# A change to a kernel

A Trainium2 kernel in raw Bass. Each change is traced through the code before it is run; then its result is given, and at the end why.

## The inputs

From the reference program:

~~~python
D_MODEL = 1024
BATCH = 1
SEQ = 256
DEPTH = 1
DEC_BATCH = 1
DEC_SEQ = 4096
PAST_LEN = 512
GRID_W = 64
D_MIX = 1024
W_GRP = 256
HEAD_DIM = 64
N_HEADS_A = W_GRP // HEAD_DIM
WIN_H = 8
WIN_W = 16
CONV_W = 3
N_FOURIER = 4
N_HEADS_D = 4
DK = 64
DV = 64
GATE_RANK = 16
GLA_TAU = 16.0
CHUNK = 64
RMS_EPS = 1e-6
N_IN = 14 * W_GRP + 2 * GATE_RANK
kernel_name = 'hybrid_dit_na_conv_fnet_gla_step'
_drawn_inputs = setup_inputs
def setup_inputs(seed: int = 0) -> dict:
    key = jax.random.key(seed)
    ks = jax.random.split(key, 24)
    nrm = lambda kk, shape, s: jax.random.normal(kk, shape, jnp.float32) * s
    return {
        'x_prompt': nrm(ks[0], (BATCH, SEQ, D_MODEL), 1.0),
        'x_sample': nrm(ks[1], (DEC_BATCH, DEC_SEQ, D_MODEL), 1.0),
        'cache_k': nrm(ks[2], (DEC_BATCH, DEPTH, N_HEADS_A, PAST_LEN, HEAD_DIM), 1.0),
        'cache_v': nrm(ks[3], (DEC_BATCH, DEPTH, N_HEADS_A, PAST_LEN, HEAD_DIM), 1.0),
        'state_gla': nrm(ks[4], (DEC_BATCH, DEPTH, 2, N_HEADS_D, DK, DV), 0.5),
        'c': nrm(ks[5], (DEC_BATCH, D_MODEL), 1.0),
        'c_ctx': nrm(ks[6], (D_MODEL,), 1.0),
        'norm_g': 1.0 + nrm(ks[7], (DEPTH, D_MODEL), 0.02),
        'w_mod': nrm(ks[8], (DEPTH, D_MODEL, 3 * D_MODEL), 0.5 * D_MODEL ** -0.5),
        'b_mod': nrm(ks[9], (DEPTH, 3 * D_MODEL), 0.02),
        'w_in': nrm(ks[10], (DEPTH, D_MODEL, N_IN), D_MODEL ** -0.5),
        'q_norm_g': 1.0 + nrm(ks[11], (DEPTH, HEAD_DIM), 0.02),
        'k_norm_g': 1.0 + nrm(ks[12], (DEPTH, HEAD_DIM), 0.02),
        'rpb': nrm(ks[13], (DEPTH, N_HEADS_A, 2 * WIN_H - 1, 2 * WIN_W - 1), 0.1),
        'conv_w': nrm(ks[14], (DEPTH, CONV_W, W_GRP), CONV_W ** -0.5),
        'gla_up_f': nrm(ks[15], (DEPTH, GATE_RANK, W_GRP), GATE_RANK ** -0.5),
        'gla_bias_f': nrm(ks[16], (DEPTH, W_GRP), 0.1),
        'gla_up_b': nrm(ks[17], (DEPTH, GATE_RANK, W_GRP), GATE_RANK ** -0.5),
        'gla_bias_b': nrm(ks[18], (DEPTH, W_GRP), 0.1),
        'gla_norm_g': 1.0 + nrm(ks[19], (DEPTH, DV), 0.02),
        'w_out': nrm(ks[20], (DEPTH, D_MIX, D_MODEL), D_MIX ** -0.5),
    }
def setup_inputs(seed=0):
    import zlib
    import numpy as np
    out = dict(_drawn_inputs(seed))
    spreads = {}
    factors = {'cache_k': 8.0,
     'cache_v': 8.0,
     'state_gla': 8.0,
     'q_norm_g': 8.0,
     'k_norm_g': 3.13,
     'rpb': 8.0,
     'gla_norm_g': 8.0}
    for name, (base, spread) in spreads.items():
        noise = np.random.default_rng([zlib.crc32(name.encode()), seed]).standard_normal(out[name].shape)
        drawn = base * np.exp(spread * noise) if base else spread * noise
        out[name] = __import__('jax').numpy.asarray(drawn.astype(out[name].dtype))
    for name, factor in factors.items():
        out[name] = (out[name] * factor).astype(out[name].dtype)
    return out
~~~

## The kernel

This version passes the check below. Parts that the changes do not touch are left out, as marked.

~~~python
from contextlib import ExitStack, contextmanager
import numpy as np
import concourse.bass as bass
from concourse import mybir
F32 = mybir.dt.float32
F32R = mybir.dt.float32r
ACT = mybir.ActivationFunctionType
ALU = mybir.AluOpType
AX = mybir.AxisListType
P = 128
DM = 1024
K8 = DM // P
N_PROMPT = 256
N_GRID = 4096
N_TOK = N_GRID + N_PROMPT
GRID_W = 64
ROWS = N_GRID // GRID_W
PAST = 512
W_GRP = 256
HD = 64
NH = 4
WIN_H = 8
WIN_W = 16
RANK = 16
# ... lines 25 to 29 left out
QA, KA, VA, GA, BB, CB, HB, GB, UC, GC, QD, KD, VD, GD, AF = (W_GRP * n for n in range(15))
P1_V, P1_G, P1_GD, P1_W = 0, 256, 512, 768
R_V, R_G, R_GD, R_VD, R_W = 512, 768, 1024, 1280, 1536
SCAN_W = 1040
QB_R, QB_C, WIN_KR, WIN_KC = 8, 16, 15, 32
# ... lines 35 to 40 stand in the diff
@contextmanager
def stage(nc):
    with ExitStack() as ctx:
        sems = []
        def sem(name):
            sems.append(nc.alloc_semaphore(name=name))
            return sems[-1]
# ... lines 48 to 51 left out
def ahead(eng, *values):
    for v in values:
        if not isinstance(v, int):
            eng.compute_val(v)
def kind(t):
    return int(isinstance(t, int) and t >= N_GRID // P)
def tile_pairs(eng, apart=2):
# ... lines 59 to 72 left out
def modulation_stage(nc, io, keep, begun):
    with stage(nc) as (ctx, new_sem):
        sb = lambda name, shape, dt=F32: ctx.enter_context(nc.sbuf_tensor("m_" + name, shape, dt))
        sem = lambda name: new_sem("m_" + name)
        SLOTS = 4
        BLOCKS = 3 * DM // 512
# ... lines 79 to 91 left out
        ps_m = [ctx.enter_context(nc.psum_tensor(f"m_ps{n}", [P, 512], F32)) for n in range(BLOCKS)]
        small_in, idn, silu_c, c_mm, c_sb, rows_mm, rows_sb, scaled, out_done = (
            sem(n) for n in ("small_in", "idn", "silu_c", "c_mm", "c_sb", "rows_mm", "rows_sb", "scaled", "out_done"))
        w_in = [sem(f"w_in{n}") for n in range(SLOTS)]
# ... lines 96 to 99 left out
        block = ctx.enter_context(nc.Block())
# ... lines 101 to 199 left out
        last = pe.matmul(out, left_lo(k), right_hi(k), start=False, stop=(k == K8 - 1))
    return last
def weight_pieces(blocks):
    out, at, group = [], 0, 0
# ... lines 204 to 211 left out
def token_tiles(eng, first, apart):
    grid = N_GRID // P
    for t in range(first):
        yield t, t % 2, 0
    with eng.Fori(first // 2, (grid - apart) // 2) as n:
        for s in range(2):
            yield n * 2 + s, s, 0
# ... lines 219 to 231 stand in the diff
        ps = lambda name, shape: ctx.enter_context(nc.psum_tensor(pre + name, shape, F32))
        sem = lambda name: new_sem(pre + name)
        if which == 0:
            w_a = sb("w_a", [P, K8, 4 * RANK], F32R)
        kept = width - 2 * RANK if which == 0 else width
        w_hi = sb("w_hi", [P, K8, kept], F32R)
        w_lo = sb("w_lo", [P, K8, kept], F32R)
        def halves(k, nk, wd, a0):
            if wd == 2 * RANK:
                return w_a[:, k:k + nk, 0:wd], w_a[:, k:k + nk, wd:2 * wd]
            at = a0 - 2 * RANK if kept < width and a0 >= 1024 else a0
# ... lines 243 to 250 left out
        ps_m = [ps(f"ps_m{g}", [P, 512]) for g in range(G)]
# ... lines 252 to 255 left out
        w_in = [sem(f"w_in{s}") for s in range(4)]
# ... lines 257 to 261 left out
        if which == 0:
            rows = begun["rows"]
            w_raw = begun["w_raw"]
# ... lines 265 to 282 left out
            ps_g = ps("ps_g", [P, 4, P])
# ... lines 284 to 290 left out
        else:
            w_raw = [sb(f"w_raw{s}", [P, 1024]) for s in range(4)]
            rows = [sb(f"rows{s}", [P, 3, W_GRP]) for s in range(2)]
# ... lines 294 to 313 stand in the diff
        eps = sb("eps", [P, 9])
        block = ctx.enter_context(nc.Block())
        FIRST = 2
        SENDS = 9 * 16
# ... lines 318 to 323 stand in the diff
            apart, at = ((512, 1024), (520, 512))[d]
            to = io["scan"][d, bass.ds(t, 1)].rearrange("a k n -> (a k) n")
            for h in range(2):
                half = slice(h * HD, h * HD + HD)
                eng.dma_start(to[:, 0:2 * apart].rearrange("k (x n) -> k x n", x=2)[:, :, h * 2 * P:(h + 1) * 2 * P],
                              turned[half, 2 * d:2 * d + 2, :]).then_inc(gla_sent, 16)
                eng.dma_start(to[:, at + 4 * h:at + 4 * h + 4], dec[half, d, :]).then_inc(gla_sent, 16)
# ... lines 331 to 334 left out
        def _(sp):
            def load_rows(t, s, j):
                sp.dma_start(xr[s][:, :], token_rows(io, "x_columns" if which else "x_sample", "x_prompt", t, j)).then_inc(xr_in[s], 16)
            def load_turned(t, s, j):
                src = io["x_prompt_t"][t - N_GRID // P:t - N_GRID // P + 1] if j else io["x_columns_t" if which else "x_sample_t"][bass.ds(t, 1)]
                sp.dma_start(xt[s][:, :, :], src.rearrange("a p k t -> (a p) k t")).then_inc(xt_in[s], 16)
# ... lines 341 to 343 left out
            for n, (k, nk, c0, wd, a0, _) in enumerate(pieces):
                if begun and n < 4:
                    continue
# ... lines 347 to 352 stand in the diff
                             io["w_in"][0, k * P:(k + nk) * P, c0:c0 + wd].rearrange("(k p) n -> p k n", p=P)).then_inc(w_in[n % 4], 16)
                if n == 4:
                    sp.wait_ge(sq_done, 1)
# ... lines 356 to 361 left out
                send_direction(sp, t, 0)
                send_direction(sp, t, 1)
                send_keys(sp, t)
# ... lines 365 to 372 stand in the diff
                keys = slice(row_base(b) * GRID_W, (row_base(b) + WIN_KR) * GRID_W)
                for to, name, p, at in (("q_hi", "qk_hi", 0, queries), ("q_lo", "qk_lo", 0, queries), ("k_hi", "qk_hi", 2, keys), ("k_lo", "qk_lo", 2, keys)):
                    sp.dma_start(early[to][:, :, :].bitcast(F32), io[name][p:p + 2, :, at].rearrange("p k t -> k p t")).then_inc(early_in, 16)
            for t, s, j in token_tiles(sp, FIRST, 4):
                if early and isinstance(t, int) and t == 1:
                    load_early()
                tok = t * P
# ... lines 380 to 386 stand in the diff
                    load_rows(t + 3, 1 - s, kind(t + 3))
                if more(t, 2):
                    sp.wait_ge(lo_done, t + 1)
                    load_turned(t + 2, s, kind(t + 2))
                if which == 0:
# ... lines 392 to 400 left out
                    if j:
                        sp.wait_ge(qk_ready, t + 1)
                        for name, c0 in (("new_cache_k", W_GRP), ("new_cache_v", R_V)):
                            sp.dma_start(io[name][0, 0, :, tok - N_GRID:tok - N_GRID + P, :].rearrange("h s d -> s h d"),
                                         rows[s][:, c0:c0 + W_GRP].rearrange("s (h d) -> s h d", h=NH)).then_inc(cache_out, 16)
                    sp.wait_ge(qkl_sb, t + 2)
                    sp.dma_start(io["qk_lo"][:, :, bass.ds(tok, P)].rearrange("b p t -> p b t"), qkl[:, :, :].bitcast(F32)).then_inc(t_sent[1], 16)
                else:
# ... lines 409 to 416 stand in the diff
                    if j:
                        sp.dma_start(io["conv_u"][tok + SKIP[j]:tok + SKIP[j] + P, :], rows[s][:, 0, :]).then_inc(rows_sent[s], 16)
                        sp.dma_start(io["gates_bc"][tok:tok + P, :], gates).then_inc(rows_sent[s], 16)
                    else:
                        columns = lambda a: a.rearrange("(a b) c -> b a c", b=GRID_W)[bass.ds(2 * t, 2)]
                        sp.dma_start(columns(io["conv_u"][SKIP[j]:SKIP[j] + N_GRID, :]), rows[s][:, 0, :]).then_inc(rows_sent[s], 16)
                        sp.dma_start(columns(io["gates_bc"][0:N_GRID, :]), gates).then_inc(rows_sent[s], 16)
            if which == 0:
# ... lines 425 to 430 left out
                    sp.wait_ge(t_sent[s], 16 * (LAST + 2))
                    sp.wait_ge(rows_sent[s], 16 + 48 * (LAST // 2 + 1))
# ... lines 433 to 439 stand in the diff
                sp.wait_ge(early_in, 4 * 16)
        @block.gpsimd
        def _(pool):
            pool.memset(half_pow[:, :], -0.5).then_inc(consts, 1)
            pool.memset(eps[:, 0:1], DM * EPS).then_inc(consts, 1)
# ... lines 445 to 452 left out
            else:
# ... lines 454 to 459 left out
                for d, (w, b) in enumerate((("gla_up_f", "gla_bias_f"), ("gla_up_b", "gla_bias_b"))):
                    for part in range(2):
                        at = (2 * part + d) * RANK
# ... lines 463 to 472 left out
                pool.tensor_tensor(diag[s][:, :], keep["ident"][:, :], rstd[s][:, :].broadcast_to([P, P]), ALU.mult).then_inc(diag_done, 1)
# ... lines 474 to 491 left out
            for t, s, j in token_tiles(pool, FIRST, 2):
# ... lines 493 to 496 left out
                if which == 0:
# ... lines 498 to 503 left out
                    pool.tensor_tensor(la[:, :, :], la[:, :, :], cum[:, :, :], ALU.subtract).then_inc(la_done, 1)
                    rests(t)
            if which == 0:
                keys(LAST)
        @block.scalar
        def _(act):
            if which == 0:
# ... lines 511 to 526 stand in the diff
                    act.wait_ge(ve_done, t - 1)
                act.activation(xr[s][:, :], xr[s][:, :], ACT.Square, accum_out=ss[s][:, :]).then_inc(sq_done, 1)
            def high(t, s):
                act.wait_ge(mm, t * G + G)
                act.wait_ge(shifted, t + 1)
                act.activation(h_hi[s][:, :, :], xt[s][:, :, :], ACT.Copy).then_inc(hi_done, 1)
# ... lines 533 to 553 left out
            def keep_keys(t):
# ... lines 555 to 557 left out
                act.activation(ke_rows, ps_g[:, :, :].rearrange("p a b -> p (a b)"), ACT.Copy).then_inc(ke_sb, 1)
            square(0, 0)
            for n, (k, nk, c0, wd, a0, _) in enumerate(pieces):
                if n == 3:
# ... lines 562 to 567 stand in the diff
            act.wait_ge(w_lo_done, len(pieces))
            for t, s, j in token_tiles(act, FIRST, 2):
# ... lines 570 to 572 left out
                if which == 0:
# ... lines 574 to 596 left out
                    act.activation(dq[:, :, :].rearrange("k a c -> k (a c)"), ps_g[:, :, :].rearrange("p a b -> p (a b)"), ACT.Copy).then_inc(dq_sb, 1)
                    decays(t)
# ... lines 599 to 623 stand in the diff
                act.wait_ge(ki_done, LAST + 1)
                send_direction(act, LAST, 1)
# ... lines 626 to 628 left out
        @block.tensor
        def _(pe):
# ... lines 631 to 636 left out
            def turn_keys(t):
                pe.wait_ge(ke_done, 2 * t + 2)
                pe.wait_ge(dq_sb, t + 1)
                for b in range(4):
# ... lines 641 to 659 stand in the diff
                def group(g):
# ... lines 661 to 667 stand in the diff
                    if which == 0 and g == G_A:
                        if not first:
                            pe.wait_ge(abs_done, t)
                            pe.wait_ge(neg_done, t)
                    else:
                        pe.wait_ge(bank_free[g], t + 1)
                    if b - a < P:
                        for k in range(K8 - 1):
                            pe.matmul(ps_m[g][0:4 * RANK, 0:P], w_a[:, k, :], h_hi[s][:, k, :], start=(k == 0), stop=False)
                        for k in range(K8):
                            pe.matmul(ps_m[g][0:2 * RANK, 0:P], w_a[:, k, 0:2 * RANK], h_lo[s][:, k, :], start=False, stop=False)
                        pe.matmul(ps_m[g][0:4 * RANK, 0:P], w_a[:, K8 - 1, :], h_hi[s][:, K8 - 1, :], start=False, stop=True).then_inc(mm, 1)
                        return
                    if kept < width and g > G_A:
                        a, b = a - 2 * RANK, b - 2 * RANK
                    product(pe, ps_m[g][:, 0:b - a], lambda k: h_hi[s][:, k, :], lambda k: h_lo[s][:, k, :],
                            lambda k: w_hi[:, k, a:b], lambda k: w_lo[:, k, a:b], split_yet if first else None).then_inc(mm, 1)
# ... lines 685 to 688 left out
                if which == 0:
# ... lines 690 to 704 left out
                    if not first:
                        group(G_VD)
                    pe.wait_ge(bank_free[G_QKD], t + 2)
                    if not first:
                        pe.wait_ge(ke_sb, t)
                    for b in range(4):
# ... lines 711 to 731 stand in the diff
        def _(dve):
            for s in range(2):
                dve.sem_inc(rows_sent[s], 16)
            if begun:
                for s in range(2):
                    dve.sem_inc(xr_in[s], 16)
# ... lines 738 to 764 left out
            norm(0, 0, 0)
            for n, (k, nk, c0, wd, a0, _) in enumerate(pieces):
# ... lines 767 to 772 stand in the diff
            if which == 0:
                dve.wait_ge(small_in, 32)
                dve.tensor_scalar(gqk[:, NH * HD:(NH + 1) * HD], gqk[:, NH * HD:(NH + 1) * HD], HD ** 0.5, None,
                                  ALU.mult).then_inc(gqk_set, 1)
                dve.wait_ge(gqk_set, 1)
                for h in range(1, NH):
# ... lines 779 to 782 left out
            for t, s, j in token_tiles(dve, FIRST, 2):
                if which == 0:
# ... lines 785 to 809 left out
                    dve.tensor_tensor_scan(cum[:, 0, :], reset[:, :], la[:, 0, :], 0.0, ALU.mult, ALU.add)
                    dve.tensor_tensor_scan(cum[:, 1, ::-1], reset[:, :], la[:, 1, ::-1], 0.0, ALU.mult, ALU.add).then_inc(cum_done, 1)
                    dve.wait_ge(qkt_sb, t + 2)
                    dve.wait_ge(t_sent[1], t * 16 + 16)
                    dve.tensor_tensor(qkl[:, :, :], ps_q[:, :, :], qkt[:, :, :], ALU.subtract).then_inc(qkl_sb, 1)
                else:
# ... lines 816 to 823 stand in the diff
                    dve.tensor_tensor(rows[s][:, 0, :], ps_m[1][:, W_GRP:512], h_b[:, :], ALU.mult).then_inc(bank_free[1], 1)
            if which == 0:
                queries(LAST)
def query_tiles(eng):
    block = lambda jb: 7 if jb == 0 else jb - 1
# ... lines 829 to 841 left out
def attention_scan_stage(nc, io, keep, early, fourier):
    PT = N_PROMPT // P
    CC = PAST // P
    C = P // 2
    WIN_P = 4 * P
    DIRS = range(2)
    STEPS = N_TOK // P
    GRID_T = N_GRID // P
    BLOCKS = ROWS // QB_R
    BQ = QB_R * GRID_W
    BK = WIN_KR * GRID_W
    LAST_STEP = STEPS - 1
    with stage(nc) as (ctx, new_sem):
        sb = lambda name, shape, dt=F32: ctx.enter_context(nc.sbuf_tensor("a_" + name, shape, dt))
        sem = lambda name: new_sem("a_" + name)
        two = lambda name, shape, dt=F32: [sb(f"{name}{s}", shape, dt) for s in range(2)]
        psum = lambda name: ctx.enter_context(nc.psum_tensor("a_" + name, [P, 512], F32))
# ... lines 859 to 881 left out
        ps_w = [psum(f"ps_w{n}") for n in range(2)]
# ... lines 883 to 885 left out
        ps_g = psum("ps_g")
# ... lines 887 to 900 left out
        fourier_in = sem("fourier_in")
        block = ctx.enter_context(nc.Block())
# ... lines 903 to 925 left out
        def _(sp):
# ... lines 927 to 955 left out
            def load_bias(e, b):
                for q in range(QB_R):
                    r = b * QB_R + q
                    first = min(max(r - WIN_H // 2, 0), ROWS - WIN_H)
                    at = (first - row_base(b)) * WIN_KC
# ... lines 961 to 973 left out
            for tile in query_tiles(sp):
# ... lines 975 to 1004 left out
                if b is None:
                    sp.dma_start(io["ya"][i * P:(i + 1) * P, :], o_sb[c % 2][:, :]).then_inc(o_sent[c % 2], 16)
                else:
                    sp.dma_start(io["ya"][bass.ds(b * BQ, BQ), :].rearrange("(r x) n -> r x n", x=GRID_W)[:, c * QB_C:(c + 1) * QB_C, :],
                                 o_sb[c % 2][:, :]).then_inc(o_sent[c % 2], 16)
                if not isinstance(i, int) or i:
                    sp.wait_ge(od_done, i)
# ... lines 1012 to 1019 stand in the diff
            for d in DIRS:
                sp.dma_start(io["od"][d, bass.ds(tile_of(d, LAST_STEP) * P, P), :], od_sb[LAST_STEP % 2][:, d, :]).then_inc(od_sent[LAST_STEP % 2], 16)
            sp.wait_ge(new_done, STEPS + 1)
            for d in DIRS:
                sp.dma_start(io["new_state_gla"][0, 0, d].rearrange("h k v -> k h v"), s_at[here(d), :].rearrange("k (h v) -> k h v", h=NH)).then_inc(st_out, 16)
# ... lines 1025 to 1277 left out
        def _(dve):
# ... lines 1279 to 1315 left out
            first = (0, 0, BLOCKS - 1, 0, 0)
# ... lines 1317 to 1343 left out
def fourier_stage(nc, io, keep, early):
    GROUPS = 8
    BANKS = 6
    SLOTS = 4
# ... lines 1348 to 1426 stand in the diff
    with stage(nc) as (ctx, new_sem):
        sb = lambda name, shape, dt=F32: ctx.enter_context(nc.sbuf_tensor("o_" + name, shape, dt))
        sem = lambda name: new_sem("o_" + name)
        two = lambda name, shape, dt=F32: [sb(f"{name}{s}", shape, dt) for s in range(2)]
        w_hi = sb("w_hi", [P, K8, DM], F32R)
        w_lo = sb("w_lo", [P, K8, DM], F32R)
# ... lines 1433 to 1440 left out
        ya = two("ya", [P, W_GRP])
        g_ad = two("g_ad", [P, 2, W_GRP])
        gbc = two("gbc", [P, 2, W_GRP])
        yc = two("yc", [P, W_GRP])
        od = two("od", [P, 2, W_GRP])
# ... lines 1446 to 1461 left out
        ps_y = [[ctx.enter_context(nc.psum_tensor(f"o_ps_y{s}{h}", [P, 512], F32)) for h in range(2)] for s in range(2)]
        w_in = [sem(f"w_in{s}") for s in range(4)]
        w_hi_done, w_lo_done, small_in, taps_in, gn_in, gn_done, pow_set = (
            sem(n) for n in ("w_hi_done", "w_lo_done", "small_in", "taps_in", "gn_in", "gn_done", "pow_set"))
# ... lines 1466 to 1471 left out
        sent = [sem(f"sent{s}") for s in range(2)]
        block = ctx.enter_context(nc.Block())
        @block.sync
        def _(sp):
            def load_mix(t, s):
                j = kind(t)
                tok = t * P
# ... lines 1479 to 1656 left out
def build(nc, io):
    with ExitStack() as ctx:
        sb = lambda name, shape: ctx.enter_context(nc.sbuf_tensor(name, shape, F32))
        keep = {"ident": sb("ident", [P, P]), "mod": sb("mod", [P, 2, K8, 2])}
        with ExitStack() as inner:
# ... lines 1662 to 1664 left out
            begun["w_raw"] = [begin(f"w_raw{s}", [P, 1024]) for s in range(2)] + [begun["rows"][s][:, 0:1024] for s in range(2)]
            modulation_stage(nc, io, keep, begun)
            projection_stage(nc, io, keep, 0, begun)
        with ExitStack() as inner:
            first = lambda name, cols: inner.enter_context(nc.sbuf_tensor(name, [P, 2, cols], F32R))
            early = {"k_hi": first("k_hi0", WIN_KR * GRID_W), "k_lo": first("k_lo0", WIN_KR * GRID_W),
# ... lines 1671 to 1677 stand in the diff
def dft_tables():
# ... lines 1679 to 1696 stand in the diff
OUTPUTS = [("y_prompt", (1, N_PROMPT, DM)), ("y_sample", (1, N_GRID, DM)), ("new_cache_k", (1, 1, NH, N_PROMPT, HD)),
# ... lines 1698 to 1705 stand in the diff
    nc = bacc.Bacc("TRN2", target_bir_lowering=False, num_devices=1)
    arrays, io = {}, {}
    for name in NAMES:
        arrays["in_" + name] = np.ascontiguousarray(inputs[name])
    for name in ("x_sample", "x_prompt"):
        tiles = inputs[name][0].reshape(-1, P, K8, P).transpose(0, 3, 2, 1)
        arrays["in_" + name + "_t"] = np.ascontiguousarray(tiles)
# ... lines 1713 to 1718 stand in the diff
    for name, a in arrays.items():
        io[name[3:]] = nc.dram_tensor(name, a.shape, F32, kind="ExternalInput").ap()
    for name, shape in OUTPUTS:
        io[name] = nc.dram_tensor("out_" + name, shape, F32, kind="ExternalOutput").ap()
    for name, shape in SCRATCH:
        io[name] = nc.dram_tensor("s_" + name, shape, F32, kind="Internal").ap()
# ... lines 1725 to 1727 left out
~~~

## The check

Each version is built for the chip and then run in the instruction-level simulator with its race detector on. The run must end, and the outputs must be finite and agree with the reference within bounds. A version can fail by a data race, a semaphore race, a deadlock, NaN or inf, wrong values, a read of memory that it has not written, or a refusal by the build. The simulator fills memory that was never written with NaN and refuses most reads of bytes that still belong to an earlier tile.

## Change 1, to the kernel above

~~~diff
--- before.py
+++ after.py
@@ -35,6 +35,9 @@
 COL_BASE = (0, 8, 24, 32)
 COL_TYPE = (0, 1, 1, 2)
 N_WIN = WIN_KR * WIN_KC
+CH = 64
+N_COS, N_SIN = 33, 31
+K1 = 33
 def row_base(b):
     return min(max(b * QB_R - WIN_H // 2, 0), ROWS - WIN_KR)
 SKIP = (1, 2)
@@ -219,13 +222,18 @@
     for t in range(grid - apart, LAST + 1):
         yield t, t % 2, kind(t)
 PASS_BLOCKS = [[(QA, 1024), (AF, 2 * RANK), (QD, 1024)], [(UC, 512), (BB, 1024)]]
+def waves(a, kind):
+    v = a.rearrange("p (f c) -> p f c", c=CH)
+    return v[:, :, N_COS:] if kind else v[:, :, :N_COS]
 def projection_stage(nc, io, keep, which, begun=None, early=None):
     blocks = PASS_BLOCKS[which]
     pieces = weight_pieces(blocks)
+    if which == 1:
+        pieces[:4] = [(None, 0, 0, 0, 0, 0)] * 2 + [(k, 4, GC, W_GRP, W_GRP, 0) for k in (0, 4)]
     width = sum(n for _, n in blocks)
     G = pieces[-1][5] + 1
     G_QK, G_V, G_A, G_QKD, G_VD = range(5)
-    starts = [min(p[4] for p in pieces if p[5] == g) for g in range(G)] + [width]
+    starts = [0 if which == 1 and g == 0 else min(p[4] for p in pieces if p[5] == g) for g in range(G)] + [width]
     with stage(nc) as (ctx, new_sem):
         pre = f"p{which}_"
         sb = lambda name, shape, dt=F32: ctx.enter_context(nc.sbuf_tensor(pre + name, shape, dt))
@@ -294,20 +302,17 @@
             zero = sb("zero", [1, W_GRP])
             silu_g = sb("silu_g", [P, W_GRP])
             h_b = sb("h_b", [P, W_GRP])
-            u_tok = sb("u_tok", [P, W_GRP])
-            u_t = sb("u_t", [P, 2, P])
-            dft = sb("dft", [P, 2 * P])
-            g_sb = [sb(f"g_sb{s}", [P, 2, W_GRP]) for s in range(2)]
-            ps_u = ps("ps_u", [P, 2, P])
-            ps_g = ps("ps_g", [P, 2, 2, P])
-            table = sb("table", [P, 2, P])
+            basis = sb("basis", [P, CH])
+            g_sb = [sb(f"g_sb{s}", [P, W_GRP]) for s in range(2)]
+            table = sb("table", [P, 2, 2 * K1])
             y_sb = [sb(f"y_sb{s}", [P, 2, W_GRP]) for s in range(2)]
-            ps_y = [ps(f"ps_y{z}", [P, W_GRP]) for z in range(2)]
+            ps_u = [ps(f"ps_u{z}", [P, 4, 2, CH]) for z in range(2)]
+            ps_y = [ps(f"ps_y{z}", [P, 512]) for z in range(2)]
+            ps_w = [ps_u, [y[:, :].rearrange("p (k f c) -> p k f c", k=4, f=2) for y in ps_y]]
             y_mm, y_done = sem("y_mm"), sem("y_done")
             y_sent = [sem(f"y_sent{s}") for s in range(2)]
             g_sent = sem("g_sent")
-            u_done, u_mm, u_sb, dft_mm, dft_sb, hg_done, rows_done, zero_out = (
-                sem(n) for n in ("u_done", "u_mm", "u_sb", "dft_mm", "dft_sb", "hg_done", "rows_done", "zero_out"))
+            wu_mm, g_done, zero_out = (sem(n) for n in ("wu_mm", "g_done", "zero_out"))
             early_in = sem("early_in")
         ss, ve, rstd = ([sb(f"{n}{s}", [P, 1]) for s in range(2)] for n in ("ss", "ve", "rstd"))
         half_pow = sb("half_pow", [P, 8])
@@ -318,6 +323,8 @@
         def mm_at(t, n):
             return t * G + n + 1 + 2 * G
         GRID_T = N_GRID // P
+        def basis_part(w, n, z):
+            return w[:, 4 * n:4 * n + 4, 0:W_GRP].rearrange("p k (f e c) -> p k f e c", e=2, c=CH)[:, :, :, z, :]
         def more(t, n):
             return not (isinstance(t, int) and t + n > LAST)
         def send_direction(eng, t, d):
@@ -347,6 +354,11 @@
                 if n == 4 and not begun:
                     load_rows(1, 1, 0)
                     load_turned(1, 1, 0)
+                if k is None:
+                    sp.dma_start(w_raw[n][:, :], io["w_u_t"][n]).then_inc(w_in[n], 16)
+                    continue
+                if n == 4 and which == 1:
+                    sp.wait_ge(wu_mm, 2)
                 if n >= 4:
                     sp.wait_ge(w_lo_done, n - 3)
                 sp.dma_start(w_raw[n % 4][:, 0:nk * wd].rearrange("p (k n) -> p k n", k=nk),
@@ -365,8 +377,7 @@
             def send_columns(t, s):
                 sp.wait_ge(y_done, t + 1)
                 for r in range(2):
-                    for z in range(2):
-                        sp.dma_start(io["y1"][:, r, bass.ds(2 * t, 2)][:, z], y_sb[s][64 * r:64 * r + 64, z, :]).then_inc(y_sent[s], 16)
+                    sp.dma_start(io["y1"][r, bass.ds(2 * t, 2)].rearrange("z k c -> k z c"), y_sb[s][K1 * r:K1 * r + K1, :, :]).then_inc(y_sent[s], 16)
             def load_early():
                 b = ROWS // QB_R - 1
                 queries = slice(b * QB_R * GRID_W, (b + 1) * QB_R * GRID_W)
@@ -380,7 +391,7 @@
                 if which == 0:
                     ahead(sp, (t - 1) * P * (2 * W_GRP * 4), (t - 1) * (HD * SCAN_W * 4), tok * (2 * W_GRP * 4))
                 if which == 1:
-                    ahead(sp, t - 1, (t - 1) * (2 * 8 * W_GRP * 4), t * (2 * W_GRP * 4), t * (4 * W_GRP * 4))
+                    ahead(sp, t - 1, (t - 1) * (2 * K1 * W_GRP * 4), t * (2 * W_GRP * 4), t * (4 * W_GRP * 4))
                 ahead(sp, t + 1, t + 2, tok * 4, tok * (P1_W * 4), tok * (4 * W_GRP), (t + 3) * (P * DM * 4), (t + 2) * (P * DM * 4))
                 if more(t, 3):
                     sp.wait_ge(sq_done, t + 2)
@@ -409,8 +420,8 @@
                     if not (isinstance(t, int) and (t == 0 or t > GRID_T)):
                         send_columns(t - 1, 1 - s)
                     if j:
-                        sp.wait_ge(dft_sb, t + 2)
-                        sp.dma_start(io["g"][:, tok - N_GRID:tok - N_GRID + P, :].rearrange("r t c -> t r c"), g_sb[s][:, :, :]).then_inc(g_sent, 16)
+                        sp.wait_ge(g_done, t + 1)
+                        sp.dma_start(io["g"][tok - N_GRID:tok - N_GRID + P, :], g_sb[s][:, :]).then_inc(g_sent, 16)
                     sp.wait_ge(bank_free[0], t + 2)
                     sp.wait_ge(bank_free[1], t + 2)
                     gates = rows[s][:, 1:3, :].rearrange("t a c -> t (a c)")
@@ -433,7 +444,7 @@
                 sp.wait_ge(cache_out, 64)
             else:
                 for s in range(2):
-                    sp.wait_ge(y_sent[s], 64 * (GRID_T // 2))
+                    sp.wait_ge(y_sent[s], 32 * (GRID_T // 2))
                     sp.wait_ge(rows_sent[s], 16 + 32 * (LAST // 2 + 1))
                 sp.wait_ge(g_sent, 32)
                 sp.wait_ge(zero_out, 48)
@@ -511,16 +522,14 @@
                 act.dma_start(gqk[:, 0:HD], io["q_norm_g"].broadcast_to([P, HD])).then_inc(small_in, 16)
                 act.dma_start(gqk[:, 4 * HD:5 * HD], io["k_norm_g"].broadcast_to([P, HD])).then_inc(small_in, 16)
             else:
-                act.dma_start(dft[:, :], io["dft64"]).then_inc(small_in, 16)
+                act.dma_start(basis[:, :], io["dft_basis"]).then_inc(small_in, 16)
                 for z in range(2):
-                    act.dma_start(table[64 * z:64 * z + 64, :, :], io["dft_first"].rearrange("(r a) n -> a r n", r=2)).then_inc(small_in, 16)
+                    act.dma_start(table[64 * z:64 * z + 64, :, :], io["dft_first"]).then_inc(small_in, 16)
             for g in range(G):
                 act.sem_inc(bank_free[g], 1)
             if which == 0:
                 act.sem_inc(qkt_sb, 1)
                 act.preload_act_table_set("natural_log_exp_and_others")
-            else:
-                act.sem_inc(dft_sb, 1)
             def square(t, s):
                 act.wait_ge(xr_in[s], (t - s) * 8 + 16)
                 if not isinstance(t, int) or t > 1:
@@ -562,6 +571,12 @@
                     high(0, 0)
                 if n == 4:
                     square(1, 1)
+                if k is None:
+                    act.wait_ge(wu_mm, n + 1)
+                    for z in range(2):
+                        last = act.activation(basis_part(w_hi, n, z), ps_w[n][z][:, :, :, :], ACT.Copy)
+                    last.then_inc(w_hi_done, 1)
+                    continue
                 act.wait_ge(w_in[n % 4], 16 * (n // 4 + 1))
                 act.activation(halves(k, nk, wd, a0)[0], w_raw[n % 4][:, 0:nk * wd].rearrange("p (k n) -> p k n", k=nk),
                                ACT.Copy).then_inc(w_hi_done, 1)
@@ -599,25 +614,23 @@
                 else:
                     stored = (t - s) * 16 + 16
                     act.wait_ge(mm, mm_at(t, 0))
-                    act.activation(u_tok[:, :], ps_m[0][:, 0:W_GRP], ACT.Copy).then_inc(u_done, 1)
+                    if not isinstance(t, int) or t > 1:
+                        act.wait_ge(y_mm, t - 1)
+                    act.activation(g_sb[s][:, :], ps_m[0][:, 0:W_GRP], ACT.Copy).then_inc(g_done, 1)
                     act.wait_ge(rows_sent[s], stored)
                     act.activation(rows[s][:, 2, :], ps_m[0][:, W_GRP:512], ACT.Silu).then_inc(bank_free[0], 1)
                     if more(t, 1):
                         high(t + 1, 1 - s)
-                    if not (isinstance(t, int) and (t == 0 or t > GRID_T)):
-                        act.wait_ge(y_mm, t)
-                        if not isinstance(t, int) or t > 2:
-                            act.wait_ge(y_sent[1 - s], (t - 2 + s) * 32)
+                    if not (isinstance(t, int) and t >= GRID_T):
+                        act.wait_ge(y_mm, t + 1)
+                        if not isinstance(t, int) or t > 1:
+                            act.wait_ge(y_sent[s], (t - s) * 16)
                         for z in range(2):
-                            last = act.activation(y_sb[1 - s][:, z, :], ps_y[z][:, :], ACT.Copy)
+                            last = act.activation(y_sb[s][0:2 * K1, z, :], ps_y[z][0:2 * K1, 0:W_GRP], ACT.Copy)
                         last.then_inc(y_done, 1)
                     act.wait_ge(mm, mm_at(t, 2))
                     act.activation(h_b[:, :], ps_m[2][:, 0:W_GRP], ACT.Copy)
                     act.activation(silu_g[:, :], ps_m[2][:, W_GRP:512], ACT.Silu).then_inc(bank_free[2], 1)
-                    act.wait_ge(dft_mm, t + 1)
-                    if not isinstance(t, int) or t > 1:
-                        act.wait_ge(y_mm, t - 1)
-                    act.activation(g_sb[s][:, :, :].rearrange("t r (f c) -> t f r c", f=2), ps_g[:, :, :, :], ACT.Copy).then_inc(dft_sb, 1)
             if which == 0:
                 act.wait_ge(dec_done, LAST + 1)
                 act.wait_ge(qd_done, LAST + 1)
@@ -641,19 +654,31 @@
                     last = pe.transpose(ps_g[:, b, :], ke[:, b // 2, (b % 2) * P:(b % 2) * P + P], keep["ident"][:, :])
                 last.then_inc(ke_mm, 1)
             def first_step(t, s):
-                pe.wait_ge(dft_sb, t + 2)
+                pe.wait_ge(g_done, t + 1)
                 if not isinstance(t, int) or t:
                     pe.wait_ge(y_done, t)
                 for r in range(2):
                     for z in range(2):
                         half = slice(64 * z, 64 * z + 64)
-                        last = pe.matmul(ps_y[z][:, :], table[half, r, :], g_sb[s][half, r, :], start=(r == 0), stop=(r == 1))
+                        last = pe.matmul(waves(ps_y[z][0:2 * K1, 0:W_GRP], r), table[half, r, :], waves(g_sb[s][half, :], r), start=True, stop=True)
                 last.then_inc(y_mm, 1)
+            def turn_basis(n):
+                for k in range(4):
+                    for f in range(2):
+                        for z in range(2):
+                            half = slice(64 * z, 64 * z + 64)
+                            last = pe.matmul(ps_w[n][z][:, k, f, :], w_raw[f][half, (4 * n + k) * P:(4 * n + k + 1) * P], basis[half, :], start=True, stop=True)
+                last.then_inc(wu_mm, 1)
             spread_norm(0, 0)
             pe.wait_ge(small_in, 32 if which == 0 else 48)
             if which == 0:
                 pe.wait_ge(up_in, 96)
                 pe.wait_ge(consts, 8)
+            else:
+                for n in range(2):
+                    pe.wait_ge(w_in[n], 16)
+                for n in range(2):
+                    turn_basis(n)
             for t, s, j in token_tiles(pe, FIRST, 2):
                 pe.wait_ge(lo_done, t + 1)
                 first = isinstance(t, int) and t == 0
@@ -661,7 +686,7 @@
                     a, b = starts[g], starts[g + 1]
                     def split_yet(k):
                         for n, (k0, _, _, _, _, of) in enumerate(pieces):
-                            if of == g and k0 == k:
+                            if of == g and k0 == k or k0 is None and g == 0 and k == 4 * n:
                                 pe.wait_ge(w_lo_done, n + 1)
                     if not first or b - a < P:
                         pe.wait_ge(w_lo_done, sum(1 for p in pieces if p[5] <= g))
@@ -711,21 +736,9 @@
                         last = pe.transpose(ps_g[:, b, :], dq_rows[:, b * P:(b + 1) * P], keep["ident"][:, :])
                     last.then_inc(dq_mm, 1)
                 else:
-                    if not (isinstance(t, int) and (t == 0 or t > GRID_T)):
-                        first_step(t - 1, 1 - s)
-                    if first:
-                        group(2)
-                    pe.wait_ge(u_done, t + 1)
-                    for f in range(2):
-                        last = pe.transpose(ps_u[:, f, :], u_tok[:, f * P:(f + 1) * P], keep["ident"][:, :])
-                    last.then_inc(u_mm, 1)
-                    if not first:
-                        group(2)
-                    pe.wait_ge(u_sb, t + 1)
-                    pe.wait_ge(dft_sb, t + 1)
-                    for f in range(2):
-                        last = pe.matmul(ps_g[:, f], u_t[:, f, :], dft[:, :].rearrange("p (r c) -> p r c", r=2), start=True, stop=True)
-                    last.then_inc(dft_mm, 1)
+                    if not (isinstance(t, int) and t >= GRID_T):
+                        first_step(t, s)
+                    group(2)
             if which == 0:
                 turn_keys(LAST)
         @block.vector
@@ -767,6 +780,11 @@
                 if n == 1:
                     low(0, 0)
                 dve.wait_ge(w_hi_done, n + 1)
+                if k is None:
+                    for z in range(2):
+                        last = dve.tensor_tensor(basis_part(w_lo, n, z), ps_w[n][z][:, :, :, :], basis_part(w_hi, n, z), ALU.subtract)
+                    last.then_inc(w_lo_done, 1)
+                    continue
                 high_part, low_part = halves(k, nk, wd, a0)
                 dve.tensor_tensor(low_part, w_raw[n % 4][:, 0:nk * wd].rearrange("p (k n) -> p k n", k=nk),
                                   high_part, ALU.subtract).then_inc(w_lo_done, 1)
@@ -816,8 +834,6 @@
                     if more(t, 1):
                         norm(t + 1, 1 - s, kind(t + 1))
                         low(t + 1, 1 - s)
-                    dve.wait_ge(u_mm, t + 1)
-                    dve.tensor_copy(u_t[:, :, :], ps_u[:, :, :]).then_inc(u_sb, 1)
                     dve.wait_ge(rows_sent[s], (t - s) * 16 + 16)
                     dve.wait_ge(bank_free[2], t + 2)
                     dve.tensor_tensor(rows[s][:, 1, :], ps_m[1][:, 0:W_GRP], silu_g[:, :], ALU.mult)
@@ -1012,8 +1028,8 @@
                     for d in DIRS:
                         sp.dma_start(io["od"][d, bass.ds(tile_of(d, i - 1) * P, P), :], od_sb[1 - c % 2][:, d, :]).then_inc(od_sent[1 - c % 2], 16)
                 if isinstance(i, int) and 26 <= i < 30:
-                    g = i - 26
-                    sp.dma_start(fourier["mid"][:, 8 * g:8 * g + 8, :], io["y1"][g].rearrange("r b q c -> (r b) q c")).then_inc(fourier_in, 16)
+                    ks = slice(8 * (i - 26), 8 * (i - 26) + 8 + (i == 29))
+                    sp.dma_start(fourier["mid"][:, ks, :], io["y1"][:, :, ks, :].rearrange("r b k c -> (r b) k c")).then_inc(fourier_in, 16)
                 if isinstance(i, int) and i == 30:
                     sp.dma_start(fourier["second"][:, :, :], io["dft_second"]).then_inc(fourier_in, 16)
             sp.wait_ge(od_done, STEPS)
@@ -1348,79 +1364,79 @@
     with stage(nc) as (ctx, new_sem):
         sb = lambda name, shape, dt=F32: ctx.enter_context(nc.sbuf_tensor("f_" + name, shape, dt))
         sem = lambda name: new_sem("f_" + name)
-        second = early["second"]
-        mid = [early["mid"], sb("mid1", [P, 32, W_GRP])]
+        second, mid = early["second"], early["mid"]
         yx = [sb(f"yx{s}", [P, 4, W_GRP]) for s in range(SLOTS)]
+        sines = [sb(f"sines{s}", [P, 2, NH, N_SIN]) for s in range(2)]
         whole = sb("whole", [P, 2, 2, N_PROMPT])
-        gp = sb("gp", [P, 2, 2, W_GRP])
+        gp = sb("gp", [P, 2, W_GRP])
         yp = sb("yp", [P, 2, W_GRP])
         ps = [ctx.enter_context(nc.psum_tensor(f"f_ps{b}", [P, 2, W_GRP], F32)) for b in range(BANKS)]
         ps_p = ctx.enter_context(nc.psum_tensor("f_psp", [P, 2, W_GRP], F32))
-        gp_in = sem("gp_in")
-        group_in = [sem(f"group_in{i}") for i in range(GROUPS)]
-        filled = sem("filled")
-        freed = [sem("freed_act"), sem("freed_dve")]
+        gp_in, filled, sines_done, edges_done, joined, yp_sent = (sem(n) for n in ("gp_in", "filled", "sines_done", "edges_done", "joined", "yp_sent"))
         sent = [sem(f"sent{s}") for s in range(SLOTS)]
-        yp_mm, yp_sb, yp_sent = sem("yp_mm"), sem("yp_sb"), sem("yp_sent")
         block = ctx.enter_context(nc.Block())
         yv = io["yc"][0:N_GRID, :].rearrange("(k2 k1) c -> k2 k1 c", k1=64)
-        def evict(copy, n):
-            return copy(yx[n // 2 % SLOTS][:, n % 2 * 2:n % 2 * 2 + 2, :], ps[n % BANKS][:, :, :])
+        STEPS = 2 * GROUPS + 1
+        by_group = lambda a: a.rearrange("p j (f c) -> p j f c", c=CH)
+        source = lambda n: by_group((ps[n % BANKS] if n < 2 * GROUPS else ps_p)[:, :, :])
+        target = lambda n: by_group(yx[n // 2 % SLOTS][:, n % 2 * 2:n % 2 * 2 + 2, :] if n < 2 * GROUPS else yp[:, :, :])
+        def slot_free(eng, n):
+            if n // 2 >= SLOTS and n < 2 * GROUPS:
+                eng.wait_ge(sent[n // 2 % SLOTS], 32 * (n // 2 // SLOTS))
         @block.sync
         def _(sp):
-            for i in range(GROUPS // 2, GROUPS):
-                at = 8 * i - 32
-                sp.dma_start(mid[1][:, at:at + 8, :], io["y1"][i].rearrange("r b q c -> (r b) q c")).then_inc(group_in[i], 16)
+            for i in range(GROUPS):
+                sp.wait_ge(edges_done, 2 * i + 2)
+                sp.wait_ge(joined, 2 * i + 2)
+                for z in range(2):
+                    sp.dma_start(yv[:, 8 * i + 4 * z:8 * i + 4 * z + 4, :], yx[i % SLOTS][64 * z:64 * z + 64, :, :]).then_inc(sent[i % SLOTS], 16)
+            sp.wait_ge(edges_done, STEPS)
+            sp.wait_ge(joined, STEPS)
+            sp.dma_start(io["yc"][N_GRID:N_TOK, :].rearrange("(j p) c -> p j c", p=P), yp[:, :, :]).then_inc(yp_sent, 16)
             for s in range(SLOTS):
                 sp.wait_ge(sent[s], 32 * (GROUPS // SLOTS))
+            sp.wait_ge(yp_sent, 16)
         @block.gpsimd
         def _(pool):
+            pool.dma_start(gp[:, :, :], io["g"].rearrange("(j p) c -> p j c", p=P)).then_inc(gp_in, 16)
             for r in range(2):
-                pool.dma_start(gp[:, r, :, :], io["g"][r].rearrange("(j p) c -> p j c", p=P)).then_inc(gp_in, 16)
                 pool.dma_start(whole[:, r, :, :], io["dft_whole"][r].rearrange("(j p) k -> p j k", p=P)).then_inc(gp_in, 16)
         @block.tensor
         def _(pe):
             for n in range(2 * GROUPS):
-                if n % 2 == 0 and n >= GROUPS:
-                    pe.wait_ge(group_in[n // 2], 16)
                 if n >= BANKS:
-                    pe.wait_ge(freed[n % 2], (n - BANKS) // 2 + 1)
+                    pe.wait_ge(edges_done, n - BANKS + 1)
+                    pe.wait_ge(joined, n - BANKS + 1)
                 for j in range(2):
                     for z in range(2):
                         k1 = 8 * (n // 2) + 4 * z + n % 2 * 2 + j
-                        last = pe.matmul(ps[n % BANKS][64 * z:64 * z + 64, j, :], second[:, k1, :], mid[k1 // 32][:, k1 % 32, :], start=True, stop=True)
+                        last = pe.matmul(ps[n % BANKS][64 * z:64 * z + 64, j, :], second[:, k1, :], mid[:, k1 if k1 < 32 else 64 - k1, :], start=True, stop=True)
                 last.then_inc(filled, 1)
-            pe.wait_ge(gp_in, 64)
+            pe.wait_ge(gp_in, 48)
             for kc in range(2):
                 for r in range(2):
                     for j in range(2):
-                        last = pe.matmul(ps_p[:, kc, :], whole[:, r, j, kc * P:(kc + 1) * P], gp[:, r, j, :],
-                                         start=(r == 0 and j == 0), stop=(r == 1 and j == 1))
-            last.then_inc(yp_mm, 1)
+                        last = pe.matmul(waves(ps_p[:, kc, :], r), whole[:, r, j, kc * P:(kc + 1) * P], waves(gp[:, j, :], r), start=(j == 0), stop=(j == 1))
+            last.then_inc(filled, 1)
         @block.scalar
         def _(act):
-            copy = lambda to, src: act.activation(to, src, ACT.Copy)
-            for i in range(GROUPS):
-                act.wait_ge(filled, 2 * i + 1)
-                if i >= SLOTS:
-                    act.wait_ge(sent[i % SLOTS], 32 * (i // SLOTS))
-                evict(copy, 2 * i).then_inc(freed[0], 1)
-                act.wait_ge(freed[0], i + 1)
-                act.wait_ge(freed[1], i + 1)
-                for z in range(2):
-                    act.dma_start(yv[:, 8 * i + 4 * z:8 * i + 4 * z + 4, :], yx[i % SLOTS][64 * z:64 * z + 64, :, :]).then_inc(sent[i % SLOTS], 16)
-            act.wait_ge(yp_mm, 1)
-            act.activation(yp[:, :, :], ps_p[:, :, :], ACT.Copy).then_inc(yp_sb, 1)
-            act.wait_ge(yp_sb, 1)
-            act.dma_start(io["yc"][N_GRID:N_TOK, :].rearrange("(j p) c -> p j c", p=P), yp[:, :, :]).then_inc(yp_sent, 16)
-            act.wait_ge(yp_sent, 16)
+            for n in range(STEPS):
+                act.wait_ge(filled, n + 1)
+                if n >= 2:
+                    act.wait_ge(joined, n - 1)
+                act.activation(sines[n % 2][:, :, :, :], source(n)[:, :, :, N_COS:], ACT.Copy).then_inc(sines_done, 1)
+                slot_free(act, n)
+                act.activation(target(n)[:, :, :, 0:N_COS:N_COS - 1], source(n)[:, :, :, 0:N_COS:N_COS - 1], ACT.Copy).then_inc(edges_done, 1)
         @block.vector
         def _(dve):
-            for i in range(GROUPS):
-                dve.wait_ge(filled, 2 * i + 2)
-                if i >= SLOTS:
-                    dve.wait_ge(sent[i % SLOTS], 32 * (i // SLOTS))
-                evict(dve.tensor_copy, 2 * i + 1).then_inc(freed[1], 1)
+            for n in range(STEPS):
+                dve.wait_ge(sines_done, n + 1)
+                slot_free(dve, n)
+                whole_sign = n < GROUPS or n == 2 * GROUPS
+                first, mirrored = (ALU.subtract, ALU.add) if whole_sign else (ALU.add, ALU.subtract)
+                cosines = source(n)[:, :, :, 1:N_COS - 1]
+                dve.tensor_tensor(target(n)[:, :, :, 1:N_COS - 1], cosines, sines[n % 2][:, :, :, :], first)
+                dve.tensor_tensor(target(n)[:, :, :, CH - 1:N_COS - 1:-1], cosines, sines[n % 2][:, :, :, :], mirrored).then_inc(joined, 1)
 def output_stage(nc, io, keep):
     PIECES = [(h, m) for h in range(2) for m in range(K8 // 2)]
     LOADS = 9
@@ -1671,7 +1687,7 @@
                      "q_hi": first("q_hi0", QB_R * GRID_W), "q_lo": first("q_lo0", QB_R * GRID_W)}
             projection_stage(nc, io, keep, 1, None, early)
             fourier = {"second": inner.enter_context(nc.sbuf_tensor("f_second", [P, 64, 64], F32)),
-                       "mid": inner.enter_context(nc.sbuf_tensor("f_mid0", [P, 32, W_GRP], F32))}
+                       "mid": inner.enter_context(nc.sbuf_tensor("f_mid", [P, K1, W_GRP], F32))}
             attention_scan_stage(nc, io, keep, early, fourier)
             fourier_stage(nc, io, keep, fourier)
         output_stage(nc, io, keep)
@@ -1679,18 +1695,19 @@
     wave = lambda a, b, n: 2 * np.pi * ((np.outer(a, b) % n) / n)
     r = np.arange(64)
     s64, sg = 64 ** -0.5, 8.0
-    eye2 = np.eye(2)
-    dft64 = np.concatenate([np.kron(eye2, np.cos(wave(r, r, 64)) / sg), np.kron(eye2, -np.sin(wave(r, r, 64)) / sg)], 1)
-    c, s = np.cos(wave(r, r, 64)) * s64, np.sin(wave(r, r, 64)) * s64
-    first = np.block([[c, -s], [s, c]])
+    cos_k, sin_k = np.arange(N_COS), np.arange(1, N_SIN + 1)
+    basis = np.concatenate([np.cos(wave(r, cos_k, CH)), np.sin(wave(r, sin_k, CH))], 1) / sg
+    k1 = np.arange(K1)
+    c, s = np.cos(wave(r, k1, 64)) * s64, np.sin(wave(r, k1, 64)) * s64
+    first = np.stack([np.concatenate([c, -s], 1), np.concatenate([s, c], 1)], 1)
     second = np.zeros((128, 64, 64))
     for k1 in range(64):
         ph = wave(r, k1 + 64 * r, N_GRID)
-        second[:64, k1], second[64:, k1] = np.cos(ph) * s64, np.sin(ph) * s64
+        second[:64, k1], second[64:, k1] = np.cos(ph) * s64, np.sin(ph) * (s64 if k1 < 32 else -s64)
     n = np.arange(N_PROMPT)
     ph = wave(n, n, N_PROMPT)
     whole = np.stack([np.cos(ph), np.sin(ph)]) * N_PROMPT ** -0.5
-    return {"dft64": dft64, "dft_first": first, "dft_second": second, "dft_whole": whole}
+    return {"dft_basis": np.concatenate([basis, basis]), "dft_first": first, "dft_second": second, "dft_whole": whole}
 NAMES = ["x_prompt", "x_sample", "cache_k", "cache_v", "state_gla", "c", "c_ctx", "norm_g", "w_mod", "b_mod",
          "w_in", "q_norm_g", "k_norm_g", "rpb", "conv_w", "gla_up_f", "gla_bias_f", "gla_up_b", "gla_bias_b",
          "gla_norm_g", "w_out"]
@@ -1698,8 +1715,8 @@
            ("new_cache_v", (1, 1, NH, N_PROMPT, HD)), ("new_state_gla", (1, 1, 2, NH, HD, HD))]
 SCRATCH = [("mod", (2, DM)), ("p1", (N_TOK, P1_W)), ("qk_hi", (4, P, N_TOK)), ("qk_lo", (4, P, N_TOK)), ("scan", (2, N_TOK // P, HD, SCAN_W)),
            ("kv", (2, N_TOK, 2 * W_GRP)), ("btab", (3, NH, QB_C, 2 * WIN_H - 1, WIN_KC)), ("conv_u", (N_TOK + 3, W_GRP)),
-           ("gates_bc", (N_TOK, 2 * W_GRP)), ("g", (2, N_PROMPT, W_GRP)), ("ya", (N_TOK, W_GRP)),
-           ("y1", (8, 2, 64, 8, W_GRP)), ("yc", (N_TOK, W_GRP)), ("od", (2, N_TOK, W_GRP))]
+           ("gates_bc", (N_TOK, 2 * W_GRP)), ("g", (N_PROMPT, W_GRP)), ("ya", (N_TOK, W_GRP)),
+           ("y1", (2, 64, K1, W_GRP)), ("yc", (N_TOK, W_GRP)), ("od", (2, N_TOK, W_GRP))]
 def kernel(**inputs):
     import concourse.bacc as bacc
     from concourse.bass_utils import run_bass_kernel_spmd
@@ -1713,6 +1730,7 @@
     by_column = inputs["x_sample"][0].reshape(ROWS, GRID_W, DM).transpose(1, 0, 2)
     arrays["in_x_columns"] = np.ascontiguousarray(by_column.reshape(1, N_GRID, DM))
     arrays["in_x_columns_t"] = np.ascontiguousarray(by_column.reshape(-1, P, K8, P).transpose(0, 3, 2, 1))
+    arrays["in_w_u_t"] = np.ascontiguousarray(inputs["w_in"][0, :, UC:UC + W_GRP].T.reshape(2, P, DM))
     arrays["in_cache_k_t"] = np.ascontiguousarray(inputs["cache_k"][0, 0].transpose(2, 0, 1))
     for name, table in dft_tables().items():
         arrays["in_" + name] = np.ascontiguousarray(table.astype(np.float32))
~~~

### Trace

1. Hunks in order.
 - Constants CH, N_COS=33, N_SIN=31, K1=33.
 - `waves`; `pieces[:4]` and `starts` for pass 1.
 - Pass-1 buffers: basis, g_sb, table, y_sb, ps_u, ps_y; new wu_mm and g_done.
 - `basis_part`; sp piece loop; send_columns; y1 address hint; prompt g store; tail waits.
 - act constants, basis pieces, tile loop. PE `first_step`, `turn_basis`, `split_yet`, tile tail. dve basis pieces; u_t copy gone.
 - Attention stage: y1 loads into `mid`.
 - fourier stage rewritten: sines, edges_done, joined.
 - `mid` 33 rows; tables; scratch y1 and g; input w_u_t.

2. Pieces. Group 0 is 512 columns wide and w_raw holds 1024, so the old four pieces were k=0,2,4,6 with nk=2. The new four are two None entries and GC at k=0,4 with wd=256 (4*256=1024, fits), a0=256. GC follows UC, so columns 256..511 are the right ones. The length is unchanged, so `act.wait_ge(w_lo_done, len(pieces))` keeps its count. `split_yet` at k=0 waits 1 (n=0) and 3 (n=2); at k=4 it waits 2 and 4. Each covers the four k's that follow.

3. Are the new names written before use? w_u_t is `(2, P, DM)` from the transposed UC columns and `io["w_u_t"][n]` is [128,1024]. dft_basis is (128,64), dft_first (64,2,66); three loads make small_in 48, and PE waits 48. PE also waits `w_in[0]` and `w_in[1]` at 16 before `turn_basis`. These closures read only loaded bytes.

4. turn_basis: stationary [64,128], moving [64,64], output [128,64] at [k,f]. Row halves z=0 and z=1 target different banks (`ps_w[n][0]`, `ps_w[n][1]`). That matters because the Trainium skill's PSUM page forbids two row tiles on one bank at once. Each output is a lone start/stop product; a later start clears bits in the bank, not data. Channel f*128+z*64+c lands through `basis_part` at head 2f+z, which matches.

5. Does slot reuse race? sp at n=4 runs `sp.wait_ge(wu_mm, 2)` and `w_lo_done` 1 before refilling w_raw[0]; n=5 overwrites w_raw[1], read last by turn_basis(1), also covered. w_in[0] then reaches 32, which act awaits for n=4.

6. Start-up cycle? act n=0 waits wu_mm 1, n=1 waits 2. PE issues spread_norm(0,0), which needs square(0,0) and which norm(0,0,0) needs, both before the piece loops; then turn_basis. No cycle. dve subtracts from ps_w[n] only after w_hi_done n+1, while act has moved to other banks.

7. Printed PSUM banks in pass 1: 3 ps_m, 2 ps_u, 2 ps_y, seven in all. Pass 0 has five ps_m, one ps_g and one full ps_q, so whatever hidden bank both passes share is at most one. Eight at most.

8. Tile loop, t=0: act waits mm_at(0,0), writes g_sb[0], g_done=1; PE first_step(0) waits g_done 1; y_mm=1; act waits y_mm 1, fills y_sb[0][0:66], y_done=1. t=2: act waits y_mm 1 (tile 0 read g_sb[0]) and y_sent[0] at 32 (tile 0's two stores). t=31: y_sent[1] at 480, fifteen earlier odd tiles. t=32, 33: y_mm 31 and 32 are reachable; no first_step. The tail total 32*16 per slot agrees. ps_y's first reuse after the basis is safe: group 0 of tile 0 already waited w_lo_done 4.

9. Could act's new wait for y_mm t+1 close a cycle? PE needs bank_free[1] at t+1, set by dve in iteration t-1 after bank_free[2] t+1, from act's iteration t-1. g_done comes earlier in act's same iteration, as does high(t+1), which dve's low(t+1) needs. Nothing points forward. Lines 685 to 688 are not printed; group(0) and group(1) are taken to stand there, since only group(2) is visible. h_b and silu_g are overwritten after mm_at(t,2), and bank_free[1] was awaited by group(1) before that.

10. first_step: output [66,4,33] or [66,4,31], moving [64,4,33/31], stationary [64,66]. z picks the bank; r=0 and r=1 use disjoint columns. All 66 by 256 values read are written.

11. Mathematics. Cosine columns hold D = c - i s times g; sine columns hold [s,c], that is i*D. The second step gives A = Re and B. Output k is A-B, output 64-k is A+B: `subtract` first, `add` mirrored. For k1>32 the stored row 64-k1 has conjugate D: with sin negated, cosines give A and sines give -B, and the signs swap at n>=8, which is k1>=32. At k1=32 the cosine row has no imaginary part and the sine row no real part, so A and -B again. Index 63:32:-1 is 31 elements opposite 1..31; 0 and 32 are edges. The prompt uses cos and sin directly with subtract first.

12. y1 is (2,64,33,256); sends write [33,2,256] views at b=2t; loads take k rows 0..7, 8..15, 16..23 and 24..32. `mid` is full and its load count stays five with `second`. The unprinted fourier_in wait can keep its value.

13. Fourier semaphores. sines[n%2] reuse waits joined n-1, meaning step n-2 ended. PE at n=6 waits edges_done 1 and joined 1. Slot reuse at n=8 waits sent 32; sp sends group i after both counts reach 2i+2. The last step is filled 17, yp stored at 17. gp_in is three loads, 48. Each DVE op takes one PSUM input; output patterns have three free dims.

14. Does dve collide with act? dve starts at sines_done n+1 while act still runs the edges copy from the same bank. Both are reads. The skill says ScalarE and VectorE reads of one bank and quadrant collide on silicon, and no wait separates them. Whether the simulator's detector counts a read-read pair is not shown; no bytes are written by either there, and their yx columns are disjoint.

15. Space. Pass 1 shrinks; the fourier stage drops 32 KiB. The attention stage grows by 1 KiB for `mid`; its total cannot be formed from printed lines.

16. Weighing: values, counts and ordering close. The riskiest new access is dve's cosine read of ps[n] beside act's edges copy; its data are closed by `dve.wait_ge(sines_done, n + 1)` and PE's two bank waits, leaving only the read-read bank question, then the 1 KiB. A pass is the expected result, with a bank conflict the main alternative.

Verdict before the run: it passes the check (chance of passing: 69 in 100).

### Result

The version failed with a data race.

~~~text
PsumBankConflict: PSUM bank conflict (core 0): DVE READ(f_ps0) and the earlier Activation READ(f_ps0) both use PSUM bank 0, partitions 0-31, and nothing orders them: the earlier instruction is Activation instruction #1514 and engine DVE is only synchronized with Activation instructions through #1513.
Prior Instruction I-15120 : ACT Activation out=[dt.float32@f_yx0_set:[[1024, 128], [32, 16]]] in=[dt.float32@f_ps0_set:[[512, 128], [32, 16]], 0, 1, 0] func=ActivationFunctionType.Copy  update:S[f_edges_done]++1
Current Instruction I-15195 : DVE TensorTensor wait:S[f_sines_done]>=1 out=[dt.float32@f_yx0_set+1:[[1024, 128], [64, 8], [1, 31]]] in=[dt.float32@f_ps0_set+1:[[512, 128], [64, 8], [1, 31]], dt.float32@f_sines0_set:[[248, 128], [1, 248]]] op=AluOpType.subtract 
~~~

## Trying a fix

Step 14 found this. At `n = 0` instruction #1514 is the `edges_done` copy from `f_ps0`; DVE's wait on `f_sines_done` reaches only #1513. Both read bank 0. A repair must make DVE's cosine reads wait for that step's `edges_done`.

~~~diff
--- before.py
+++ after.py
@@ -1432,4 +1432,5 @@
             for n in range(STEPS):
                 dve.wait_ge(sines_done, n + 1)
+                dve.wait_ge(edges_done, n + 1)
                 slot_free(dve, n)
                 whole_sign = n < GROUPS or n == 2 * GROUPS
~~~

With `edges_done` at `n + 1`, both of ACT's reads of the bank precede DVE's; ACT's next step uses another bank, and reuse six steps later passes through PE's waits on both counts. ACT needs only `joined` at `n - 1`, which the new wait does not delay in a cycle. Slot waits keep their counts. The remaining risk is a later fault or wrong values that the stop hid; a pass is likely. Chance of passing: 88 in 100.

The patched version passed the check.

The run confirms that the added `edges_done` wait cures the race; it was not run on a chip. DVE now follows both of ACT's reads, giving up only the unsafe overlap; the older `sines_done` wait becomes redundant. "A repair must" is too narrow: ACT's edges copy could instead wait for that step's `joined`. "ACT needs only `joined`" omits its `filled` and `sent` waits, which close no cycle.

## Why change 1 failed

The Trainium skill's PSUM page forbids two engines one bank and quadrant at once, reads against reads included: a ScalarE read overlapping a VectorE read raised `PSUM_COLLISION`, mostly with wrong data. On a chip the data would be at risk whenever the two overlap, which is likely as both become ready together; this was not run there. In the old stage `evict` gave act the even n and dve the odd n, hence different banks.

The trace in hindsight. Step 14 found the exact pair and stated that "no wait separates them". It then left the matter open because "Whether the simulator's detector counts a read-read pair is not shown", and step 16 ranked a conflict below a pass. The assumption was that reads which write no common bytes might be let through. Step 14 had itself cited the skill's rule that such reads collide, and the check runs with a race detector and fails a data race, so an unordered pair should have been the finding. That `sines_done` is raised before the edges activation was printed, as was the old `evict` split by parity.

Step 16's "values, counts and ordering close" contradicts step 14 on ordering. Step 13 checked the semaphores for reuse of `sines`, `yx` and the banks by PE, but did not ask which of act's reads `sines_done` covers. The patched version passed with one added wait, so the values and the 1 KiB that step 16 also weighed were not at fault.

To carry over. When a change has ScalarE and VectorE both read one PSUM bank and quadrant, check that the awaited semaphore covers the last of the first engine's accesses there, since two unordered reads there already fail the check, and collide on a chip when they overlap.
